# Gated linear, sparse and stick-breaking attention layers with pooled branch

A Trainium2 kernel in Tile, and a series of changes to it. Each change is traced through the code, then its result is given.

The kernel runs the layers one after another on 512 tokens, splitting weights and activations into high and low parts so that three matmuls stand for one fp32 product. In the stick-breaking part each slot of `SB_SLOTS` interleaves up to three generators over eight iterations: `sb_w` makes one pair's weights `W[g, pr]`, `sb_proj` makes projections for later pairs, gates and the pooled branch, and `sb_pv` transposes finished weights and multiplies them by `SV`. `sb_pv` yields sixteen times per pair, eight times after a `turned` call and eight times around the delayed `last`. The tags are small: two slots for `SW` and `zt`, three for `sg`, and PSUM banks split as `BANKS` says. Tile places the semaphores, while `manual_schedule` holds the named engines to code order.

## The inputs

The reference program's inputs, by name, type and shape:

~~~text
x: float32 [1, 512, 1024]
positions: int32 [1, 512]
pre_norm: float32 [2, 1024]
post_norm: float32 [2, 1024]
gla_w_in: float32 [1, 1024, 3088]
gla_w_gk_up: float32 [1, 16, 512]
gla_b_gk: float32 [1, 512]
gla_head_norm: float32 [1, 256]
gla_w_out: float32 [1, 1024, 1024]
nsa_w_in: float32 [1, 1024, 3632]
nsa_b_gate: float32 [1, 48]
nsa_pe_k: float32 [1, 32, 64]
nsa_pe_v: float32 [1, 32, 64]
nsa_ck_w1: float32 [1, 2048, 256]
nsa_ck_w2: float32 [1, 256, 64]
nsa_cv_w1: float32 [1, 2048, 256]
nsa_cv_w2: float32 [1, 256, 64]
nsa_w_out: float32 [1, 1024, 1024]
c_2: float32 [1, 1024]
norm_gain_2: float32 [1, 1024]
w_ada_2: float32 [1, 1024, 3072]
b_ada_2: float32 [1, 3072]
w_in_2: float32 [1, 1024, 8192]
pool_w_2: float32 [1, 4, 256, 256]
pool_scale_2: float32 [1, 1024]
w_branch_a_2: float32 [1, 1024, 1024]
w_branch_b_2: float32 [1, 1024, 1024]
w_out_2: float32 [1, 1024, 1024]
final_gain_2: float32 [1024]
~~~

## The kernel

This version passes the check below. Parts that the changes do not touch are left out, as marked.

~~~python
import math
from contextlib import ExitStack
import numpy as np
import concourse.bass as bass
import concourse.tile as tile
from concourse import mybir
from concourse.masks import make_identity
from concourse._compat import with_exitstack
F32 = mybir.dt.float32
F32R = mybir.dt.float32r
BF16 = mybir.dt.bfloat16
I32 = mybir.dt.int32
AF = mybir.ActivationFunctionType
ALU = mybir.AluOpType
AX = mybir.AxisListType
P = 128
T = 512
D = 1024
KC = D // P
NB = T // P
EPS = 1e-6
NEG = -1e30
WINDOWS = (2, 4, 8, 16)
def nsa_steps(q_at, z_at):
    seq = [("q", 0), ("p", 0), ("cmp", 0)]
    for n in range(16):
        if n < 15:
            seq.append(("p", n + 1))
        seq.append(("pv", n))
        for g in range(4):
            if g < 3 and n == 4 * g + q_at:
                seq.append(("q", g + 1))
            if n == 4 * g + 3 and g < 3:
                seq.append(("cmp", g + 1))
            if n == min(4 * g + z_at, 15):
                seq.append(("z", g))
    return seq
SB_SLOTS = (
    ((0, 0), (("q", 1, 0), ("q", 1, 1))),
    ((0, 1), (("k", 1, 0), ("k", 1, 1), ("za", 0, 0))),
    ((1, 0), (("za", 0, 1), ("q", 2, 0), ("q", 2, 1))),
    ((1, 1), (("k", 2, 0), ("k", 2, 1), ("v", 2, 0))),
    ((2, 0), (("v", 2, 1), ("q", 3, 0), ("q", 3, 1))),
    ((2, 1), (("k", 3, 0), ("k", 3, 1), ("v", 3, 0))),
    ((3, 0), (("v", 3, 1), ("za", 1, 0), ("za", 1, 1))),
    ((3, 1), (("za", 2, 0), ("za", 2, 1), ("za", 3, 0))),
    (None, (("za", 3, 1), ("u", 0, 0), ("u", 0, 1))),
)
Z_FIRST = ((0, 0), (0, 1), (3, 0), (3, 1))
BANKS = {"pj": 2, "sc": 3, "tr": 2, "pv": 1}
BND = ((0, 2), (1, 3))
NSA_STEPS = nsa_steps(2, 7)
VEC = {}
# ... lines 54 to 58 left out
NVEC = _n
@with_exitstack
def tile_kernel(ctx, tc, xT, pos, vecs, w_gla, w_glr, w_gk, w_gla_out, w_nsa, w_tok, w_nsa_out, b_gate,
                pe_k, pe_v, ck1, cv1, ck2, cv2, cvec, w_ada, w_in2, pool_w, w_ba, w_bb, w_o2, out, dbg=None):
    nc = tc.nc
    V, S, G, TE = nc.vector, nc.scalar, nc.gpsimd, nc.tensor
    cp = ctx.enter_context(tc.tile_pool(name="consts", bufs=1))
    wp = ctx.enter_context(tc.tile_pool(name="weights", bufs=2))
    dp = ctx.enter_context(tc.tile_pool(name="dram", bufs=1, space=bass.MemoryType.DRAM))
    ps = ctx.enter_context(tc.tile_pool(name="psum", bufs=2, space=bass.MemoryType.PSUM))
    def f32(ap):
        return ap.bitcast(F32)
    def f32r(ap):
        return ap.bitcast(F32R)
    def dump(name, ap):
        if dbg is not None and name in dbg:
            nc.sync.dma_start(dbg[name], ap)
    S.preload_act_table_set("natural_log_exp_and_others")
    x = cp.tile([P, KC, T], F32, name="x")
    vec = cp.tile([P, NVEC], F32, name="vec")
    nc.sync.dma_start(vec, vecs)
    def load_x(c, t0):
        nc.sync.dma_start(x[:, c:c + 2, t0:t0 + 256], xT[:, c:c + 2, t0:t0 + 256])
    def vc(name, i=0):
        o = VEC[name][0] + i
        return vec[:, o:o + 1]
    ones = cp.tile([P, P], F32, name="ones")
    V.memset(ones, 1.0)
    ident = cp.tile([P, P], F32, name="ident")
    make_identity(nc, ident)
    ident_b = cp.tile([P, P], BF16, name="ident_b")
    V.tensor_copy(ident_b, ident)
    neg = cp.tile([P, P], BF16, name="neg")
    negs = cp.tile([P, P], BF16, name="negs")
# ... lines 93 to 96 left out
    hH = cp.tile([P, KC, T], F32R, name="hH")
    hL = cp.tile([P, KC, T], F32R, name="hL")
    mod = cp.tile([P, 24], F32, name="mod")
    norms = ctx.enter_context(ExitStack())
    npl = norms.enter_context(tc.tile_pool(name="norms", bufs=1, side="right"))
    def open_norms():
        nonlocal npl
        npl = norms.enter_context(tc.tile_pool(name="norms", bufs=1, side="right"))
    splits = None
    step = 0
    def load_unit(src, u, n=256, pool=None):
        hi = (pool or wp).tile([P, KC, n], F32R, tag="wh", name="w_hi")
        lo = (pool or wp).tile([P, KC, n], F32R, tag="wl", name="w_lo")
        h = n // 2
        for j in range(2):
            raw = wp.tile([P, KC, h], F32, tag="wr", name="w_raw", bufs=2)
            nc.sync.dma_start(raw, src[2 * u + j])
            def split(s=slice(j * h, j * h + h), raw=raw):
                S.copy(hi[:, :, s], raw)
                V.tensor_sub(lo[:, :, s], raw, f32(hi[:, :, s]))
            if splits is None:
                split()
            else:
                splits.append((step + 2 + j, split))
        return hi, lo
    def run_splits(all_=False):
        while splits and (all_ or splits[0][0] <= step):
            splits.pop(0)[1]()
            if not all_:
                return
    ORDER = [(w_gla, u) for u in (8, 0, 2, 5, 6, 1, 3, 9, 10)]
    ORDER += [(w_gla_out, 0), (w_gla_out, 1), None, (w_tok, 0), (w_tok, 1)]
    ORDER += [(w_nsa, u) for u in (4, 7, 5, 6)]
    ORDER += [(w_nsa, st_[1] + (8 if st_[0] == "z" else 0)) for st_ in NSA_STEPS if st_[0] in ("q", "z")]
    ORDER += [(w_nsa_out, 0), (w_nsa_out, 1), None]
    ORDER += [(w_in2, 8), (w_in2, 9), None]
    base = {"q": 0, "k": 4, "v": 8, "za": 12, "u": 16}
    ORDER += [(w_in2, base[kd_] + g_) for _, prs_ in SB_SLOTS for kd_, g_, j_ in prs_ if j_ == 0]
    ORDER += [(w_in2, u) for u in (17, 20, 18, 21, 19, 22, 23)]
# ... lines 136 to 140 left out
    def prefetch(depth=1):
        while len(ahead) < depth and ORDER and ORDER[0]:
            o_ = ORDER.pop(0)
            ahead.append((o_, load_unit(*o_, n=280 if o_[0] is w_tok else 256)))
    def unit(src, u):
        prefetch()
        run_splits(True)
        o_, t_ = ahead.pop(0)
        assert o_[0] is src and o_[1] == u
        prefetch()
        return t_
    def go_on():
        ORDER.pop(0)
        prefetch()
    def psum(tag):
        return ps.tile([P, 512], F32, tag=tag, name="ps_" + tag, bufs=BANKS[tag])
    def proj_feat(unit, j, p, aH, aL, m=P, t0=0, tn=T):
        wh, wl = unit
        s = slice(j * P, j * P + m)
        ts = slice(t0, t0 + tn)
        for k in range(KC):
            TE.matmul(p[:m, :tn], wh[:, k, s], aH[:, k, ts], start=(k == 0), stop=False)
            TE.matmul(p[:m, :tn], wh[:, k, s], aL[:, k, ts], start=False, stop=False)
            TE.matmul(p[:m, :tn], wl[:, k, s], aH[:, k, ts], start=False, stop=(k == KC - 1))
    def feat_pieces(unit, j, p, aH, aL):
        wh, wl = unit
        s = slice(j * P, j * P + P)
        for k in range(KC):
            TE.matmul(p, wh[:, k, s], aH[:, k], start=(k == 0), stop=False)
            TE.matmul(p, wh[:, k, s], aL[:, k], start=False, stop=False)
            TE.matmul(p, wl[:, k, s], aH[:, k], start=False, stop=(k == KC - 1))
            if k % 2:
                yield
    def tok_pieces(unit, tb, p, n, aH, aL):
        wh, wl = unit
        s = slice(tb * P, tb * P + P)
        for k in range(KC):
            TE.matmul(p[:, :n], aH[:, k, s], wh[:, k, :n], start=(k == 0), stop=False)
            TE.matmul(p[:, :n], aH[:, k, s], wl[:, k, :n], start=False, stop=False)
            TE.matmul(p[:, :n], aL[:, k, s], wh[:, k, :n], start=False, stop=(k == KC - 1))
            if k % 4 == 3:
                yield
    def proj_feats(jobs, aH, aL, t0, tn):
        ts = slice(t0, t0 + tn)
        for k in range(KC):
            for (wh, wl), j, p in jobs:
                s = slice(j * P, j * P + P)
                TE.matmul(p[:, :tn], wh[:, k, s], aH[:, k, ts], start=(k == 0), stop=False)
                TE.matmul(p[:, :tn], wh[:, k, s], aL[:, k, ts], start=False, stop=False)
                TE.matmul(p[:, :tn], wl[:, k, s], aH[:, k, ts], start=False, stop=(k == KC - 1))
    def proj_toks(jobs, aH, aL):
        for k in range(KC):
            for (wh, wl), tb, p, n in jobs:
                s = slice(tb * P, tb * P + P)
                TE.matmul(p[:, :n], aH[:, k, s], wh[:, k, :n], start=(k == 0), stop=False)
                TE.matmul(p[:, :n], aH[:, k, s], wl[:, k, :n], start=False, stop=False)
                TE.matmul(p[:, :n], aL[:, k, s], wh[:, k, :n], start=False, stop=(k == KC - 1))
    HALVES = (0, 256)
    def rsqrt(v, n):
        y = npl.tile([P, 4], F32, tag="rsy", name="rsy", bufs=2)[:, :n]
        t = npl.tile([P, 4], F32, tag="rst", name="rst", bufs=2)[:, :n]
        h = npl.tile([P, 4], F32, tag="rsh", name="rsh", bufs=2)[:, :n]
        V.tensor_scalar(t.bitcast(I32), v.bitcast(I32), 1, None, op0=ALU.logical_shift_right)
        V.tensor_scalar(y.bitcast(I32), t.bitcast(I32), -1, 0x5F3759DF, op0=ALU.mult, op1=ALU.add)
        V.tensor_scalar(h, v, -0.5, None, op0=ALU.mult)
        for _ in range(3):
            V.tensor_mul(t, y, y)
            V.tensor_mul(t, t, h)
            V.scalar_tensor_tensor(y, t, 1.5, y, op0=ALU.add, op1=ALU.mult)
        return y
    class Squares:
        def __init__(self, tag, pool_adds=()):
            self.tag = tag
            self.pool_adds = pool_adds
            self.acc = npl.tile([P, 256], F32, tag="acc" + tag, name="acc", bufs=2)
        def add(self, c, src, **kw):
            if c == 0:
                S.activation(self.acc, src, AF.Square, **kw)
                return
            q = npl.tile([P, 256], F32, tag="sq" + self.tag, name="sq", bufs=2)
            S.activation(q, src, AF.Square, **kw)
            (G if c in self.pool_adds else V).tensor_add(self.acc, self.acc, q)
        def rstd(self):
            p = psum("tr")
            for b in range(2):
                TE.matmul(p[:, b:b + 1], self.acc[:, b * P:(b + 1) * P], ones[:, 0:1], start=True, stop=True)
            v = npl.tile([P, 2], F32, tag="rsv", name="rsv", bufs=2)
            V.tensor_scalar(v, p[:, 0:2], 1.0 / D, EPS, op0=ALU.mult, op1=ALU.add)
            return rsqrt(v, 2)
    def spread(y):
        r = psum("tr")
        for b in range(2):
            d = npl.tile([P, P], F32, tag="rsd", name="rsd", bufs=2)
            V.tensor_scalar(d, ident, y[:, b:b + 1], None, op0=ALU.mult)
            TE.matmul(r[:, b * P:(b + 1) * P], ones, d, start=True, stop=True)
        return r[:, :256]
    def split_h(c, ts, tmp):
        S.copy(hH[:, c, ts], tmp)
        V.tensor_sub(hL[:, c, ts], tmp, f32(hH[:, c, ts]))
    def scaled_split(c, ts, gain):
        S.activation(hH[:, c, ts], x[:, c, ts], AF.Copy, scale=gain)
        V.scalar_tensor_tensor(hL[:, c, ts], x[:, c, ts], gain, f32(hH[:, c, ts]), op0=ALU.mult, op1=ALU.subtract)
    rc = cp.tile([P, NB], F32, name="rc")
    rT = cp.tile([P, T], F32, name="rT")
    def row_scales(t0, sq):
        y = sq.rstd()
        V.tensor_copy(rc[:, t0 // P:t0 // P + 2], y)
        S.copy(rT[:, t0:t0 + 256], spread(y))
    def reload(pool, src, c, ts):
        r = pool.tile([P, 2, 256], F32, tag="xr", name="xr", bufs=2)
        nc.sync.dma_start(r, src[:, c:c + 2, ts])
        return r
    def boundary(wsrc, gain, xsrc, gain2, mods=None, keep=None):
        for t0 in HALVES:
            for c in range(KC):
                split_h(c, slice(t0, t0 + 256), x[:, c, t0:t0 + 256])
        with tc.tile_pool(name="wout", bufs=2) as pool:
            us = [unit(wsrc, u) for u in range(2)] + [load_unit(wsrc, u, pool=pool) for u in (2, 3)]
            go_on()
            def out(t0, sq, m0):
                ts = slice(t0, t0 + 256)
                jobs = [(us[m // 2], m % 2, psum("sc") if m0 % 4 else psum("pj")) for m in range(m0, m0 + 2)]
                proj_feats(jobs, hH, hL, t0, 256)
                for m in range(m0, m0 + 2):
                    p = jobs[m - m0][2]
                    sq.add(m, p[:, :256])
                    S.activation(x[:, m, ts], p[:, :256], AF.Copy, scale=vc(gain, m))
            def post(t0, sq):
                ts = slice(t0, t0 + 256)
                r = spread(sq.rstd())
                sq = Squares("x")
                for c in range(KC):
                    if c % 2 == 0:
                        xo = reload(pool, xsrc, c, ts)
                    tmp = npl.tile([P, 256], F32, tag="ntmp", name="ptmp", bufs=2)
# ... lines 276 to 283 left out
            def pre(t0, sq):
                if mods is None:
                    row_scales(t0, sq)
                    return
                ts = slice(t0, t0 + 256)
                r = spread(sq.rstd())
                for c in range(KC):
                    tmp = npl.tile([P, 256], F32, tag="ntmp", name="ntmp", bufs=2)
                    V.tensor_mul(tmp, x[:, c, ts], r)
                    S.activation(tmp, tmp, AF.Identity, scale=mods[0][:, c:c + 1], bias=mods[1][:, c:c + 1])
                    split_h(c, ts, tmp)
# ... lines 295 to 308 left out
    OFF = [0, 128, 384, 768]
    BOTH = (((0,), (1,)), ((0,), (1,)), ((0, 1),), ((0, 1),))
    def turned(pool, ws, kb, es):
        n = T - kb * P
        pt = psum("tr")
        for j, e in enumerate(es):
            for qb in range(kb, NB):
                o = j * n + (qb - kb) * P
                TE.transpose(pt[:, o:o + P], ws[e][:, OFF[qb] + kb * P:OFF[qb] + (kb + 1) * P], ident)
        m = len(es) * n
        ph = pool.tile([P, T], F32R, tag="PTh", name="PTh", bufs=2)
        pl = pool.tile([P, T], F32R, tag="PTl", name="PTl", bufs=2)
        S.copy(ph[:, :m], pt[:, :m])
        V.tensor_sub(pl[:, :m], pt[:, :m], f32(ph[:, :m]))
        return [(e, (ph[:, j * n:(j + 1) * n], pl[:, j * n:(j + 1) * n])) for j, e in enumerate(es)]
    trig = ExitStack()
    tpl = trig.enter_context(tc.tile_pool(name="trig", bufs=1))
    cosT = tpl.tile([P, T], F32, name="cosT")
    sinT = tpl.tile([P, T], F32, name="sinT")
    def rope_tables(after):
        with tc.tile_pool(name="rope", bufs=1) as rp:
            pi_ = rp.tile([P, T], I32, name="pos_i")
            nc.sync.dma_start(pi_, pos.partition_broadcast(P))
            ang = rp.tile([P, T], F32, name="ang")
# ... lines 333 to 335 left out
            MAGIC = 12582912.0
# ... lines 337 to 340 left out
            LIM = 3.1415925
            for dst, quarter in ((sinT, 0.0), (cosT, 0.25)):
                kk = rp.tile([P, T], F32, tag="kk", name="kk")
# ... lines 344 to 346 left out
                rr = rp.tile([P, T], F32, tag="rr", name="rr")
# ... lines 348 to 356 left out
    amul = cp.tile([P, 8], F32, name="amul")
    def ada_steps(ap_, after):
        cb = ap_.tile([P, D], F32, name="cb")
# ... lines 360 to 362 left out
        for j in range(24):
            wt = ap_.tile([P, D], F32, tag="wada", name="wada", bufs=2)
# ... lines 365 to 376 left out
    with tc.tile_pool(name="gla", bufs=1) as gp:
        w_hi = wp.tile([P, KC, 272], F32R, tag="wh", name="w_hi")
        w_lo = wp.tile([P, KC, 272], F32R, tag="wl", name="w_lo")
        raws = [wp.tile([P, KC, 136], F32, tag="wr", name="w_raw", bufs=2) for _ in range(2)]
# ... lines 381 to 395 left out
        wgk = gp.tile([16, 512], F32, name="wgk")
        nc.sync.dma_start(wgk, w_gk)
        keep = gp.tile([P, 8, 64], F32, name="keep")
        G.memset(keep, 1.0)
        G.memset(keep[:, :, 0:1], 0.0)
        glrT = gp.tile([16, T], F32, name="glrT")
        GV = [gp.tile([P, NB, 256], F32, tag="gv", name="gv", bufs=2) for h in range(2)]
# ... lines 403 to 406 left out
        uz0 = load_unit(w_gla, 7, pool=early.enter_context(tc.tile_pool(name="gla_first", bufs=1)))
        prefetch()
        def gla_v(h, uv, gv, tbs, then=lambda: None):
# ... lines 410 to 413 left out
            for _, tb, pv, _ in jobs:
                V.tensor_scalar(gv[:, tb], pv[:, :256], rc[:, tb:tb + 1], None, op0=ALU.mult)
                if h == 0:
                    gl = gp.tile([P, 16], F32, tag="gl", name="gl", bufs=2)
# ... lines 418 to 431 left out
        AT = [gp.tile([P, P], F32, name="aT%d" % i) for i in range(2)]
        for t_ in AT:
            G.memset(t_[64:128, 0:64], 0.0)
        B = {}
        def gla_decay(h):
            pu = psum("sc")
            TE.matmul(pu, wgk[:, h * P:(h + 1) * P], glrT, start=True, stop=True)
            e1 = gp.tile([P, T], F32, tag="e1", name="e1", bufs=2)
# ... lines 440 to 442 left out
            ls = gp.tile([P, T], F32, tag="ls", name="ls", bufs=2)
            V.tensor_scalar(ls, pu, vc("bgk", h), 0.0, op0=ALU.add, op1=ALU.min)
            V.tensor_sub(ls, ls, e1)
            b = gp.tile([P, 8, 64], F32, tag="b", name="b", bufs=4)
# ... lines 447 to 450 left out
        ON = {}
        def gla_q(h, uq):
            b = B[h]
            ex = gp.tile([P, T], F32, tag="ex", name="ex", bufs=2)
# ... lines 455 to 458 left out
            qe = gp.tile([P, NB, 3, 64], F32, tag="qe", name="qe", bufs=2)
# ... lines 460 to 464 left out
            dec = gp.tile([P, NB, 2], F32, tag="dec", name="dec", bufs=2)
            S.activation(dec.rearrange("p a b -> p (a b)"), b[:, :, 63], AF.Exp, scale=1.0 / 16)
            V.tensor_mul(qe[:, :, 2], qe[:, :, 0], dec[:, :, 0:1].to_broadcast([P, NB, 64]))
            db = gp.tile([P, NB], F32, tag="db", name="db", bufs=2)
            V.tensor_mul(db, dec[:, :, 0], dec[:, :, 1])
            return qe, dec, db
        def gla_k(h, uk, dec):
            b = B[h]
            ex2 = gp.tile([P, T], F32, tag="ex", name="ex2", bufs=2)
            S.activation(ex2, b.rearrange("p c i -> p (c i)"), AF.Exp, scale=-1.0 / 16)
            G.tensor_mul(ex2, ex2, rT)
            ex3 = gp.tile([P, 8, 64], F32, tag="ex3", name="ex3", bufs=2)
# ... lines 477 to 482 left out
            kk = gp.tile([P, NB, 3, 64], F32, tag="kk", name="kk", bufs=2)
            kb = gp.tile([P, NB, 2, 64], F32, tag="kb", name="kb", bufs=2)
# ... lines 485 to 490 left out
        def gla_z(h, uz=None):
            uz = uz or unit(w_gla, 7 + h)
            for j in range(2):
                pz = psum("pj")
                proj_feat(uz, j, pz, hH, hL)
                V.tensor_mul(gz[:, 2 * h + j], pz, rT)
        def gla_core(h, gv):
            qe, dec, db = HQ[h]
            kk, kb = HK[h]
            St = gp.tile([P, 256], F32, tag="St", name="St", bufs=2)
            on = gp.tile([P, NB, 256], F32, tag="on", name="on", bufs=4)
            ss = gp.tile([P, NB], F32, tag="ss", name="ss", bufs=2)
            for a in range(NB):
# ... lines 504 to 516 left out
                scr = gp.tile([P, 256], F32, tag="scr", name="scr", bufs=2)
                S.activation(scr, po[:, :256], AF.Square, accum_out=ss[:, a:a + 1])
                V.tensor_copy(on[:, a], po[:, :256])
                if a < NB - 1:
                    pt = psum("tr")
                    TE.transpose(pt[:, :P], kb[:, a].rearrange("p b i -> p (b i)"), ident)
                    kt = gp.tile([P, P], F32, tag="kt", name="kt", bufs=2)
# ... lines 524 to 526 left out
                    Sn = gp.tile([P, 256], F32, tag="St", name="St", bufs=2)
# ... lines 528 to 537 left out
        def gla_gate(h):
            on = ON[h]
            zz = gz[:, 2 * h:2 * h + 2].rearrange("p a t -> p (a t)")
            S.activation(zz, zz, AF.Silu)
            for j in range(2):
                pt = psum("tr")
                for a in range(NB):
                    TE.transpose(pt[:, a * P:(a + 1) * P], on[:, a, j * P:(j + 1) * P], ident)
                c = 2 * h + j
                V.scalar_tensor_tensor(gz[:, c], pt, vc("hnorm", j), gz[:, c], op0=ALU.mult, op1=ALU.mult)
# ... lines 548 to 554 left out
        steps = ada_steps(adas.enter_context(tc.tile_pool(name="ada", bufs=1)), gz[:, 3, T - 1:T])
        def ada(n):
            for _ in range(n):
                next(steps, None)
        HQ, HK = {}, {}
        for g in range(2):
# ... lines 561 to 573 left out
            if g == 0:
                for h in (0, 1):
                    gla_gate(h)
                for h in (2, 3):
                    gv = gp.tile([P, NB, 256], F32, tag="gv", name="gv", bufs=2)
# ... lines 579 to 591 left out
    x1d = dp.tile([P, KC, T], F32, name="x1d")
    rest = boundary(w_gla_out, "post0", xT, "pre1", keep=x1d)
    dump("x1", x[:])
    with tc.tile_pool(name="nsa", bufs=1) as gp:
        bg = gp.tile([P, 48], F32, name="bg")
        nc.sync.dma_start(bg, b_gate.partition_broadcast(P))
        cmask = gp.tile([P, NB, 32], F32, name="cmask")
# ... lines 599 to 601 left out
        rv = gp.tile([P, 1], F32, name="rv")
        G.memset(rv, 1.0)
        G.affine_select(rv, rv, pattern=[[0, 1]], compare_op=ALU.is_ge, fill=0.0, base=-31, channel_multiplier=1)
        K2 = gp.tile([P, 4, 2, T], F32R, name="K2")
        kcm = gp.tile([P, 2, 4, P], F32, name="kcm")
        G.memset(kcm, 0.0)
        vv = gp.tile([P, NB, 2, 4, 2, 64], F32R, name="vv")
        vcm = gp.tile([P, 4, 4, 2, 64], F32R, name="vcm")
        G.memset(f32(vcm[:]), 0.0)
        gates = gp.tile([P, NB, 48], F32, name="gates")
# ... lines 612 to 633 left out
        def rope(p1, p2):
            r1 = gp.tile([P, T], F32, tag="r1", name="r1")
            r2 = gp.tile([P, T], F32, tag="r2", name="r2")
            tm = gp.tile([P, T], F32, tag="rtm", name="rtm", bufs=2)
            V.tensor_mul(r1, p1, cosT)
            tm2 = gp.tile([P, T], F32, tag="rtm", name="rtm2", bufs=2)
            V.tensor_mul(tm2, p1, sinT)
            V.tensor_mul(tm, p2, sinT)
            V.tensor_mul(r2, p2, cosT)
            V.tensor_sub(r1, r1, tm)
            V.tensor_add(r2, r2, tm2)
            return r1, r2
        def stack(r1, r2, i):
            t_ = gp.tile([64, T], F32, tag="stk", name="stk", bufs=2)
            for n, r in enumerate((r1, r2)):
                nc.sync.dma_start(t_[32 * n:32 * n + 32], r[32 * i:32 * i + 32])
            return t_
        def rope_unit(i):
            u = unit(w_nsa, i)
            p1 = psum("pj")
            proj_feat(u, 0, p1, hH, hL)
            p2 = psum("pj")
            proj_feat(u, 1, p2, hH, hL)
            return rope(p1, p2)
        with tc.tile_pool(name="cmp", bufs=1) as xp:
            def load_w1(src, m):
                t_ = xp.tile([P, 16, P], F32, tag="cw1", name="cw1", bufs=2)
                nc.sync.dma_start(t_, src[m])
                return t_
            w1k = [load_w1(ck1, m) for m in range(2)]
            STK = []
            for which, ped in enumerate((pe_k, pe_v)):
                st = xp.tile([P, 4, T], F32, tag="cst", name="cst", bufs=1)
# ... lines 667 to 678 left out
                pe = xp.tile([P, 16], F32, tag="pe", name="pe", bufs=2)
                nc.sync.dma_start(pe, ped)
                stp = xp.tile([P, 16, 4, 31], F32, tag="csp", name="csp", bufs=2)
# ... lines 682 to 686 left out
            def compress(which, w1s, w2d):
                stp = STK[which]
                hid = xp.tile([P, 2, 4, 32], F32, tag="hid", name="hid", bufs=2)
# ... lines 690 to 697 left out
                w2 = xp.tile([P, 2, 256 if which == 0 else 64], F32, tag="cw2%d" % which, name="cw2")
# ... lines 699 to 728 left out
        with tc.tile_pool(name="nsa_at", bufs=1) as tp:
            QS = {}
            QL = [tp.tile([P, T], F32R, name="Q2s%d" % i) for i in range(4)]
            for t_ in QL:
                G.memset(f32(t_[64:128]), 0.0)
            def nsa_q(g):
                r1, r2 = rope_unit(g)
                Q = []
# ... lines 737 to 739 left out
                sc = tp.tile([P, T], F32, tag="cmp", name="csc", bufs=3)
                S.copy(sc, pc)
                for i in range(4):
                    t_ = stack(r1, r2, i)
                    q = tp.tile([P, T], F32R, tag="Q2", name="Q2", bufs=4)
# ... lines 745 to 750 left out
            def nsa_cmp(g):
# ... lines 752 to 755 left out
                Pc = tp.tile([P, NB, 4, 32], F32, tag="cmp", name="Pc", bufs=3)
# ... lines 757 to 760 left out
                st1 = tp.tile([P, 16], F32, tag="st1", name="st1")
# ... lines 762 to 764 left out
                st2 = tp.tile([P, NB, 4], F32, tag="st2", name="st2")
# ... lines 766 to 775 left out
                PcH = tp.tile([P, T], F32R, tag="cmp", name="PcH", bufs=3)
                S.copy(PcH, pt2)
                PcL = tp.tile([P, T], F32R, tag="cmp", name="PcL", bufs=3)
                V.tensor_sub(PcL, pt2, f32(PcH[:]))
                return PcH, PcL
            def nsa_p(g, i):
                h = 4 * g + i
                q, qs = QS[g][0][i]
                pbs = [tp.tile([P, 1280], F32, tag="PB", name="PB", bufs=4) for _ in range(2)]
                sm = tp.tile([P, NB, 2], F32, tag="sm", name="sm", bufs=4)
                nmx = tp.tile([P, NB, 2], F32, tag="nmx", name="nmx", bufs=4)
# ... lines 787 to 834 left out
            def nsa_z(g):
                u = unit(w_nsa, 8 + g)
                for j in range(2):
                    c = 2 * g + j
                    p = psum("pj")
                    proj_feat(u, j, p, hH, hL)
                    zz = tp.tile([P, T], F32, tag="cmp", name="zz", bufs=3)
                    V.tensor_mul(zz, p, rT)
                    S.activation(zz, zz, AF.Silu)
                    V.tensor_mul(x[:, c], x[:, c], zz)
            PB, PC = {}, {}
            for kind, n in NSA_STEPS:
# ... lines 847 to 852 left out
                elif kind == "p":
                    PB[n] = nsa_p(n // 4, n % 4)
                else:
                    nsa_pv(n // 4, n % 4, PB[n], PC[n // 4])
        dump("nsa_og", x[:])
    trig.close()
    open_norms()
    x2d = dp.tile([P, KC, T], F32, name="x2d")
# ... lines 861 to 863 left out
    with tc.tile_pool(name="sb_qk", bufs=1) as qp, tc.tile_pool(name="sb_v", bufs=2) as vp, ExitStack() as later:
        gp = None
        zero = vp.tile([P, 1], F32, name="zero", bufs=1)
        G.memset(zero, 0.0)
        TQ, TK, SV = {}, {}, {}
        QL = [qp.tile([P, T], F32R, name="SQs%d" % i) for i in range(6)]
        for t_ in QL:
            G.memset(f32(t_[64:128]), 0.0)
        def sb_split_v(g, tb, p):
            if g not in SV:
                SV[g] = vp.tile([P, NB, 4, 2, 64], F32R, tag="SV", name="SV", bufs=2)
            p = p[:, :256].rearrange("p (i d) -> p i d", i=4)
            S.copy(SV[g][:, tb, :, 0], p)
            V.tensor_sub(SV[g][:, tb, :, 1], p, f32(SV[g][:, tb, :, 0]))
        def sb_vs(uvs, t0):
            tbs = (t0 // P, t0 // P + 1)
            jobs = [(uvs[g], tb, psum("sc") if g else psum("pj"), 256) for g in range(2) for tb in tbs]
            for js in (jobs,) if t0 else (jobs[:2], jobs[2:]):
                proj_toks(js, hH, hL)
            for i, (_, tb, p, _) in enumerate(jobs):
                sb_split_v(i // 2, tb, p)
        def sb_q(g, j, p, t0=0, tn=T):
            ts = slice(t0, t0 + tn)
            for e in range(2):
                pe_ = p[64 * e:64 * e + 64, :tn]
                if t0 == 0:
                    TQ[g, 2 * j + e] = (qp.tile([P, T], F32R, tag="SQ", name="SQ", bufs=6),
                                        QL[(4 * g + 2 * j + e) % 6])
                q, qs = TQ[g, 2 * j + e]
                S.activation(q[0:64, ts], pe_, AF.Copy, scale=0.125)
                V.scalar_tensor_tensor(qs[0:64, ts], pe_, 0.125, f32(q[0:64, ts]), op0=ALU.mult, op1=ALU.subtract)
                S.copy(q[64:128, ts], f32(q[0:64, ts]))
        def sb_k(g, j, p, t0=0, tn=T):
            ts = slice(t0, t0 + tn)
            for e in range(2):
                pe_ = p[64 * e:64 * e + 64, :tn]
                if t0 == 0:
                    TK[g, 2 * j + e] = qp.tile([P, T], F32R, tag="SK", name="SK", bufs=6)
                k_ = TK[g, 2 * j + e]
                S.copy(k_[0:64, ts], pe_)
                V.tensor_sub(k_[64:128, ts], pe_, f32(k_[0:64, ts]))
        done = set()
        def sb_za(g, j, p):
            c = 2 * g + j
            zt = gp.tile([P, T], F32, tag="zt", name="zt", bufs=2)
            S.activation(zt, p, AF.Sigmoid)
            assert ((g, j) in done) == ((g, j) not in Z_FIRST)
            if (g, j) in done:
                V.tensor_mul(zt, p, zt)
                V.tensor_mul(x[:, c], x[:, c], zt)
            else:
                V.tensor_mul(x[:, c], p, zt)
            done.add((g, j, "z"))
        UNIT, UP = {}, []
        def sb_proj(kind, g, j):
            if j == 0:
                UNIT[kind] = unit(w_in2, base[kind] + g)
            if kind == "v":
                for tb in (2 * j, 2 * j + 1):
                    p = psum("pj")
                    yield from tok_pieces(UNIT[kind], tb, p, 256, hH, hL)
                    sb_split_v(g, tb, p)
                return
            p = psum("pj")
            for n_, _ in enumerate(feat_pieces(UNIT[kind], j, p, hH, hL)):
                if n_ < 3:
                    yield
            if kind == "u":
                UP.append(p)
            else:
                {"q": sb_q, "k": sb_k, "za": sb_za}[kind](g, j, p)
            yield
        W = {}
        def sb_w(g, pr):
            w = gp.tile([P, 2, 1280], F32, tag="SW", name="SW", bufs=2)
            W[g, pr] = w
            for qb in range(NB):
                n = P * (qb + 1)
                s = slice(qb * P, (qb + 1) * P)
                for es in ((0, 1),) if qb < 2 else ((0,), (1,)):
                    m = len(es)
                    p = psum("sc")[:, :m * n].rearrange("p (e n) -> p e n", e=m)
                    for j, e in enumerate(es):
                        (q, qs), k_ = TQ[g, 2 * pr + e], TK[g, 2 * pr + e]
                        TE.matmul(p[:, j], q[:, s], k_[:, 0:n], start=True, stop=False)
                        TE.matmul(p[:, j], qs[:, s], k_[:, 0:n], start=False, stop=False)
                        TE.matmul(p[:, j, n - P:n], ident_b, negs, start=False, stop=True)
                    sg = gp.tile([P, T], F32, tag="sg", name="sg",
                                 bufs=3)[:, :m * n].rearrange("p (e n) -> p e n", e=m)
                    be = gp.tile([P, T], F32, tag="be", name="be",
                                 bufs=2)[:, :m * n].rearrange("p (e n) -> p e n", e=m)
                    S.activation(be, p, AF.Sigmoid, scale=-1.0)
                    S.activation(sg, p, AF.Sigmoid)
                    sf = SF.pop(0)
                    SF.append(sf)
                    for j in range(m):
                        V.tensor_tensor_scan(sf[:, j, T - n:T][:, ::-1], be[:, j][:, ::-1],
                                             zero[:, 0:1].to_broadcast([P, n]), 1.0, ALU.mult, ALU.add)
                    G.tensor_mul(w[:, es[0]:es[-1] + 1, OFF[qb]:OFF[qb] + n], sg, sf[:, 0:m, T - n + 1:T + 1])
                    yield
        def sb_pv():
            last, PV = None, {}
            for g in range(4):
                for pr in range(2):
                    c = 2 * g + pr
                    for e in range(2):
                        for kb in range(NB):
                            (_, pair), = turned(gp, [W[g, pr][:, e_] for e_ in range(2)], kb, (e,))
                            yield
                            if last:
                                last()
                            yield
                            def last(g=g, pr=pr, c=c, e=e, kb=kb, pair=pair):
                                if kb == 0:
                                    PV["pv"] = psum("pv")
                                    if e == 0:
                                        PV["to"] = gp.tile([P, T], F32, tag="zt", name="ov",
                                                           bufs=2) if (g, pr) in Z_FIRST else x[:, c]
                                pv, dst = PV["pv"], PV["to"]
                                for p_ in pair:
                                    TE.matmul(pv[:, kb * P:], SV[g][:, kb, 2 * pr + e].rearrange("p e d -> p (e d)"),
                                              p_, start=(kb == 0 and p_ is pair[0]),
                                              stop=(kb == NB - 1 and p_ is pair[1]))
                                if kb < NB - 1:
                                    return
                                s = slice(64 * e, 64 * e + 64)
                                S.copy(dst[s], pv[64:128, :])
                                V.tensor_add(dst[s], dst[s], pv[0:64, :])
                                if e:
                                    done.add((g, pr))
                                    if (g, pr) in Z_FIRST:
                                        assert (g, pr, "z") in done
                                        G.tensor_mul(x[:, c], dst, x[:, c])
            yield
            last()
        uvs = [unit(w_in2, 8 + g) for g in range(2)]
        with tc.tile_pool(name="sb_first", bufs=2) as fp:
            uq, uk = load_unit(w_in2, 0, pool=fp), load_unit(w_in2, 4, pool=fp)
            go_on()
            for t0 in HALVES:
                sb_vs(uvs, t0)
                for u, to in ((uq, sb_q), (uk, sb_k)):
                    for j in range(2):
                        p = psum("pj")
                        proj_feat(u, j, p, hH, hL, t0=t0, tn=256)
                        to(0, j, p, t0, 256)
        gp = later.enter_context(tc.tile_pool(name="sb", bufs=1))
        SF = [gp.tile([P, 2, T + 1], F32, name="SF%d" % i) for i in range(2)]
# ... lines 1012 to 1014 left out
        E = mybir.EngineType
        splits = []
        with tc.manual_schedule(engines={E.PE, E.DVE, E.Activation, E.Pool}):
            for n, (pair, prs) in enumerate(SB_SLOTS):
                scores = sb_w(*pair) if pair else iter(())
                projs = (None for pr_ in prs for _ in sb_proj(*pr_))
                if n == 1:
                    next(pvs)
                for i in range(8):
                    step += 1
                    run_splits()
                    if n and (n, i) != (1, 0):
# ... lines 1027 to 1030 left out
                    if n:
# ... lines 1032 to 1036 left out
            run_splits(True)
        splits = None
        dump("sb_og", x[:])
    with tc.tile_pool(name="br", bufs=1) as gp:
        pH = gp.tile([P, KC, T], F32R, name="pH")
        pL = gp.tile([P, KC, T], F32R, name="pL")
        aH = gp.tile([P, KC, T], F32R, name="aH")
        aL = gp.tile([P, KC, T], F32R, name="aL")
        icnt = gp.tile([P, 16], F32, name="icnt")
        G.iota(icnt, pattern=[[1, 16]], base=1, channel_multiplier=0, allow_small_or_imprecise_dtypes=True)
        V.reciprocal(icnt, icnt)
        DD, PW = {}, {}
        def pool_diff(g, ready=None):
            win = WINDOWS[g]
            uu = None if ready else unit(w_in2, 16 + g)
            pw = gp.tile([P, 2, 256], F32, tag="zt", name="pw", bufs=4)
            nc.sync.dma_start(pw, pool_w[:, g])
            dH = gp.tile([P, 2, T], F32R, tag="dH", name="dH", bufs=2)
            dL = gp.tile([P, 2, T], F32R, tag="dL", name="dL", bufs=2)
            for j in range(2):
                p = ready[j] if ready else psum("pj")
                if not ready:
                    proj_feat(uu, j, p, hH, hL)
                u0 = gp.tile([P, T], F32, tag="zt", name="u0", bufs=4)
# ... lines 1061 to 1063 left out
                while sh < win:
                    nx = gp.tile([P, T], F32, tag="us", name="us", bufs=3)
# ... lines 1066 to 1069 left out
                d = gp.tile([P, T], F32, tag="us", name="ud", bufs=3)
# ... lines 1071 to 1073 left out
                V.tensor_sub(d[:, :win], d[:, :win], u0[:, :win])
                S.copy(dH[:, j], d)
                V.tensor_sub(dL[:, j], d, f32(dH[:, j]))
            pwh = gp.tile([P, 2, 256], F32R, tag="pwh", name="pwh")
            pwl = gp.tile([P, 2, 256], F32R, tag="pwl", name="pwl")
            S.copy(pwh, pw)
            V.tensor_sub(pwl, pw, f32(pwh[:]))
            DD[g] = dH, dL, pwh, pwl
        def pool_out(g):
            dH, dL, pwh, pwl = DD[g]
            uz = unit(w_in2, 20 + g)
            for j in range(2):
# ... lines 1086 to 1088 left out
                zt = gp.tile([P, T], F32, tag="zt", name="zt", bufs=4)
                S.activation(zt, p, AF.Sigmoid)
                V.tensor_mul(zt, p, zt)
                pm = psum("sc")
                js = slice(j * P, (j + 1) * P)
                for k in range(2):
                    TE.matmul(pm, pwh[:, k, js], dH[:, k], start=(k == 0), stop=False)
                    TE.matmul(pm, pwh[:, k, js], dL[:, k], start=False, stop=False)
                    TE.matmul(pm, pwl[:, k, js], dH[:, k], start=False, stop=(k == 1))
                V.scalar_tensor_tensor(zt, pm, vc("pscale", c), zt, op0=ALU.mult, op1=ALU.mult)
                S.copy(pH[:, c], zt)
                V.tensor_sub(pL[:, c], zt, f32(pH[:, c]))
        for g in range(4):
            pool_diff(g, None if g else UP)
            if g:
                pool_out(g - 1)
        pool_out(3)
        for c in range(KC):
            S.copy(aH[:, c], x[:, c])
            V.tensor_sub(aL[:, c], x[:, c], f32(aH[:, c]))
        def merge(src_m, src_w, oH, oL, add):
            for i in range(4):
                um = unit(w_in2, src_m + i)
                sgs = []
                for j in range(2):
                    p = psum("pj")
                    proj_feat(um, j, p, hH, hL)
                    sg = gp.tile([P, T], F32, tag="zt", name="sgm", bufs=4)
                    S.activation(sg, p, AF.Sigmoid)
                    sgs.append(sg)
                uw = unit(src_w, i)
                for j in range(2):
# ... lines 1121 to 1123 left out
                    if add:
                        V.tensor_mul(sg, p2, sg)
                        V.tensor_add(x[:, m], x[:, m], sg)
                    else:
                        V.tensor_mul(x[:, m], p2, sg)
        merge(28, w_bb, pH, pL, False)
        merge(24, w_ba, aH, aL, True)
    for t0 in HALVES:
        for c in range(KC):
            split_h(c, slice(t0, t0 + 256), x[:, c, t0:t0 + 256])
    open_norms()
    with tc.tile_pool(name="wout", bufs=2) as pool:
        us = [unit(w_o2, u) for u in range(2)] + [load_unit(w_o2, u, pool=pool) for u in (2, 3)]
        for t0 in HALVES:
            ts = slice(t0, t0 + 256)
            sq = Squares("o")
            for m in range(KC):
# ... lines 1141 to 1152 left out
def _units(w, n=P):
    w = np.asarray(w)
    k, m = w.shape
    return np.ascontiguousarray(w.reshape(k // P, P, m // n, n).transpose(2, 1, 0, 3))
def _fm(v):
    return np.asarray(v).reshape(-1, P).T
def layout(inp):
    f = {k: np.asarray(v) for k, v in inp.items()}
    a = {}
    a["xT"] = np.ascontiguousarray(f["x"][0].T.reshape(KC, P, T).transpose(1, 0, 2))
    a["pos"] = np.ascontiguousarray(f["positions"][0].astype(np.int32, copy=False))
    inv = np.float32(10000.0) ** (-np.arange(0, 64, 2, dtype=np.float32) / np.float32(64))
    parts = {"pre0": f["pre_norm"][0], "post0": f["post_norm"][0], "pre1": f["pre_norm"][1],
             "post1": f["post_norm"][1], "gain2": f["norm_gain_2"][0], "pscale": f["pool_scale_2"][0],
             "fgain": f["final_gain_2"], "bada": f["b_ada_2"][0], "bgk": f["gla_b_gk"][0],
             "hnorm": f["gla_head_norm"][0], "inv": np.tile(inv, 4)}
# ... lines 1169 to 1175 left out
    def rot(cols):
        c = cols.reshape(D, 4, 2, 32).transpose(0, 2, 1, 3)
        return c.reshape(D, 256)
# ... lines 1179 to 1202 left out
ARGS = ["xT", "pos", "vecs", "w_gla", "w_glr", "w_gk", "w_gla_out", "w_nsa", "w_tok", "w_nsa_out", "b_gate",
        "pe_k", "pe_v", "ck1", "cv1", "ck2", "cv2", "cvec", "w_ada", "w_in2", "pool_w", "w_ba", "w_bb", "w_o2"]
def kernel(**inputs):
# ... lines 1206 to 1210 left out
    for name in ARGS:
        arrays[f"in_{name}_dram"] = a[name]
        args.append(nc.dram_tensor(f"in_{name}_dram", a[name].shape, mybir.dt.from_np(a[name].dtype),
                                   kind="ExternalInput").ap())
    args.append(nc.dram_tensor("out_0_dram", (P, KC, T), F32, kind="ExternalOutput").ap())
# ... lines 1216 to 1221 left out
~~~

## The check

Each version is built for the chip and then run in the instruction-level simulator with its race detector on. The run must end, and the outputs must be finite and agree with the reference within bounds. A version can fail by a data race (a PSUM bank conflict among them), a semaphore race, a deadlock, NaN or inf, wrong values, a read of memory that it has not written, or a refusal by the build. The simulator fills memory that was never written with NaN and refuses most reads of bytes that still belong to an earlier tile. Tile gives a tile its slot at its first write; tiles of one tag take their slots in the order in which the code first writes them, while other ready work may be reordered; a deadlock over slots is found when the kernel is built.

## Change 1, to the kernel above

~~~diff
--- before.py
+++ after.py
@@ -102,8 +102,6 @@
     def open_norms():
         nonlocal npl
         npl = norms.enter_context(tc.tile_pool(name="norms", bufs=1, side="right"))
-    splits = None
-    step = 0
     def load_unit(src, u, n=256, pool=None):
         hi = (pool or wp).tile([P, KC, n], F32R, tag="wh", name="w_hi")
         lo = (pool or wp).tile([P, KC, n], F32R, tag="wl", name="w_lo")
@@ -111,19 +109,10 @@
         for j in range(2):
             raw = wp.tile([P, KC, h], F32, tag="wr", name="w_raw", bufs=2)
             nc.sync.dma_start(raw, src[2 * u + j])
-            def split(s=slice(j * h, j * h + h), raw=raw):
-                S.copy(hi[:, :, s], raw)
-                V.tensor_sub(lo[:, :, s], raw, f32(hi[:, :, s]))
-            if splits is None:
-                split()
-            else:
-                splits.append((step + 2 + j, split))
+            s = slice(j * h, j * h + h)
+            S.copy(hi[:, :, s], raw)
+            V.tensor_sub(lo[:, :, s], raw, f32(hi[:, :, s]))
         return hi, lo
-    def run_splits(all_=False):
-        while splits and (all_ or splits[0][0] <= step):
-            splits.pop(0)[1]()
-            if not all_:
-                return
     ORDER = [(w_gla, u) for u in (8, 0, 2, 5, 6, 1, 3, 9, 10)]
     ORDER += [(w_gla_out, 0), (w_gla_out, 1), None, (w_tok, 0), (w_tok, 1)]
     ORDER += [(w_nsa, u) for u in (4, 7, 5, 6)]
@@ -144,7 +133,6 @@
             ahead.append((o_, load_unit(*o_, n=280 if o_[0] is w_tok else 256)))
     def unit(src, u):
         prefetch()
-        run_splits(True)
         o_, t_ = ahead.pop(0)
         assert o_[0] is src and o_[1] == u
         prefetch()
@@ -966,9 +954,12 @@
             for g in range(4):
                 for pr in range(2):
                     c = 2 * g + pr
+                    dst = gp.tile([P, T], F32, tag="zt", name="ov", bufs=2) if (g, pr) in Z_FIRST else x[:, c]
                     for e in range(2):
+                        pv = psum("pv")
                         for kb in range(NB):
-                            (_, pair), = turned(gp, [W[g, pr][:, e_] for e_ in range(2)], kb, (e,))
+                            with tc.high_priority(400):
+                                (_, pair), = turned(gp, [W[g, pr][:, e_] for e_ in range(2)], kb, (e,))
                             yield
                             if last:
                                 last()
@@ -1012,17 +1003,13 @@
         for sf in SF:
             G.memset(sf[:, :, T:T + 1], 1.0)
         pvs = sb_pv()
-        E = mybir.EngineType
-        splits = []
-        with tc.manual_schedule(engines={E.PE, E.DVE, E.Activation, E.Pool}):
+        with tc.manual_schedule(engines={mybir.EngineType.PE}):
             for n, (pair, prs) in enumerate(SB_SLOTS):
                 scores = sb_w(*pair) if pair else iter(())
                 projs = (None for pr_ in prs for _ in sb_proj(*pr_))
                 if n == 1:
                     next(pvs)
                 for i in range(8):
-                    step += 1
-                    run_splits()
                     if n and (n, i) != (1, 0):
                         next(pvs, None)
                     next(scores, None)
@@ -1034,8 +1021,6 @@
                     pass
             for _ in pvs:
                 pass
-            run_splits(True)
-        splits = None
         dump("sb_og", x[:])
     with tc.tile_pool(name="br", bufs=1) as gp:
         pH = gp.tile([P, KC, T], F32R, name="pH")
~~~

The change splits each loaded weight half at once in `load_unit`, narrows the manual schedule to the PE, raises the priority of `turned`, and adds `dst` and `pv` requests to `sb_pv`. Two things are to be checked: whether the added requests leave the `zt` and `pv` slots available to the tiles that are written, and whether the fixed PE order lets every slot it waits on be released.

Inside `last` the line `pv, dst = PV["pv"], PV["to"]` picks the tiles in use. The new `dst` and `pv` of the generator body stand in no instruction, and a tile takes a slot only at its first write, so they take none. A written `ov` tile lives from `i=4` of its slot to the Pool multiply at `i=0` of the next, or after the loop for pair (3, 1). Each `sb_za` tile ends with its own multiplies, so two `zt` slots serve. The one `pv` bank is rewritten at `kb == 0`, a call after `S.copy` and `V.tensor_add` read it.

In slot 1 `pvs` advances 1 + 7 + 8 = 16 times, so all eight `turned` calls on `W[0, 0]` precede slot 2's scores on PE, and the third `SW` tile waits on no later PE work. The loading unit takes the `wh` and `wl` slots of the unit before the current one, whose matmuls are already behind. Activation, DVE and Pool are not held to code order, so the `sc`, `tr`, `pj` and `pv` banks empty as their readers become ready.

Verdict: it passes the check.

Result: the version passed the check.

## Change 2, to the kernel above

~~~diff
--- before.py
+++ after.py
@@ -1023,7 +1023,7 @@
                 for i in range(8):
                     step += 1
                     run_splits()
-                    if n and (n, i) != (1, 0):
+                    if n > 1 and (n, i) != (2, 0):
                         next(pvs, None)
                     next(scores, None)
                     for _ in range(4 * len(prs) * (i + 1) // 8 - 4 * len(prs) * i // 8):
~~~

The change alters the condition on the first `next(pvs, None)` of each step, so that this call starts in slot 2 instead of slot 1. Two things are to be checked: whether `W[0, 0]` is fully read in time for the third `SW` tile to be written under the fixed engine orders, and whether `done` holds each pair outside `Z_FIRST` when `sb_za` reaches it.

Slot 1 now advances `pvs` nine times: once before the loop and eight times after the projections. Five of the eight `turned` calls on `W[0, 0]` are issued by then; the others fall on the first calls at `i=1`, `i=2` and `i=3` of slot 2. Pool stands at the `i=0` multiply that first writes the third `SW` tile. Three `sg` slots carry `i=0` to `i=2`, and DVE stops at the `i=2` scan, which reuses the first `sf`. The transposes at `i=3` come before that iteration's scores; their `tr` bank was emptied at `i=1`, and no `unit` opens at `i=1` or `i=2`. PE therefore reaches them, and `W[0, 0]` is released. Later slots keep the same lag.

`last` now completes the pair of slot p at `i=4` of slot p+2. Pairs (1, 0), (1, 1) and (2, 0) enter `done` in slots 4, 5 and 6, before their `sb_za` in slots 6 and 7. Pair (2, 1) enters at `i=4` of slot 7; its `sb_za` is the eighth of twelve pieces, at `i=5`. The `Z_FIRST` pairs are gated before their `last`.

Verdict: it passes the check.

Result: the version passed the check.

## Change 3, on top of change 1

~~~diff
--- before.py
+++ after.py
@@ -37,16 +37,17 @@
     return seq
 SB_SLOTS = (
     ((0, 0), (("q", 1, 0), ("q", 1, 1))),
-    ((0, 1), (("k", 1, 0), ("k", 1, 1), ("za", 0, 0))),
-    ((1, 0), (("za", 0, 1), ("q", 2, 0), ("q", 2, 1))),
-    ((1, 1), (("k", 2, 0), ("k", 2, 1), ("v", 2, 0))),
-    ((2, 0), (("v", 2, 1), ("q", 3, 0), ("q", 3, 1))),
-    ((2, 1), (("k", 3, 0), ("k", 3, 1), ("v", 3, 0))),
-    ((3, 0), (("v", 3, 1), ("za", 1, 0), ("za", 1, 1))),
-    ((3, 1), (("za", 2, 0), ("za", 2, 1), ("za", 3, 0))),
-    (None, (("za", 3, 1), ("u", 0, 0), ("u", 0, 1))),
+    ((0, 1), (("k", 1, 0), ("k", 1, 1))),
+    ((1, 0), (("za", 0, 0), ("za", 0, 1), ("q", 2, 0))),
+    ((1, 1), (("q", 2, 1), ("k", 2, 0), ("k", 2, 1))),
+    ((2, 0), (("v", 2, 0), ("v", 2, 1), ("q", 3, 0))),
+    ((2, 1), (("q", 3, 1), ("k", 3, 0), ("k", 3, 1))),
+    ((3, 0), (("v", 3, 0), ("v", 3, 1), ("za", 1, 0))),
+    ((3, 1), (("za", 1, 1), ("za", 2, 0), ("za", 2, 1))),
+    (None, (("za", 3, 0), ("za", 3, 1))),
+    (None, (("u", 0, 0), ("u", 0, 1))),
 )
-Z_FIRST = ((0, 0), (0, 1), (3, 0), (3, 1))
+Z_FIRST = ((0, 0), (0, 1), (2, 1), (3, 0), (3, 1))
 BANKS = {"pj": 2, "sc": 3, "tr": 2, "pv": 1}
 BND = ((0, 2), (1, 3))
 NSA_STEPS = nsa_steps(2, 7)
@@ -950,7 +951,7 @@
                     G.tensor_mul(w[:, es[0]:es[-1] + 1, OFF[qb]:OFF[qb] + n], sg, sf[:, 0:m, T - n + 1:T + 1])
                     yield
         def sb_pv():
-            last, PV = None, {}
+            last = None
             for g in range(4):
                 for pr in range(2):
                     c = 2 * g + pr
@@ -964,13 +965,7 @@
                             if last:
                                 last()
                             yield
-                            def last(g=g, pr=pr, c=c, e=e, kb=kb, pair=pair):
-                                if kb == 0:
-                                    PV["pv"] = psum("pv")
-                                    if e == 0:
-                                        PV["to"] = gp.tile([P, T], F32, tag="zt", name="ov",
-                                                           bufs=2) if (g, pr) in Z_FIRST else x[:, c]
-                                pv, dst = PV["pv"], PV["to"]
+                            def last(g=g, pr=pr, c=c, dst=dst, e=e, kb=kb, pv=pv, pair=pair):
                                 for p_ in pair:
                                     TE.matmul(pv[:, kb * P:], SV[g][:, kb, 2 * pr + e].rearrange("p e d -> p (e d)"),
                                               p_, start=(kb == 0 and p_ is pair[0]),
@@ -1007,15 +1002,15 @@
             for n, (pair, prs) in enumerate(SB_SLOTS):
                 scores = sb_w(*pair) if pair else iter(())
                 projs = (None for pr_ in prs for _ in sb_proj(*pr_))
-                if n == 1:
+                if n == 2:
                     next(pvs)
                 for i in range(8):
-                    if n and (n, i) != (1, 0):
+                    if n > 1 and (n, i) != (2, 0):
                         next(pvs, None)
                     next(scores, None)
                     for _ in range(4 * len(prs) * (i + 1) // 8 - 4 * len(prs) * i // 8):
                         next(projs)
-                    if n:
+                    if n > 1:
                         next(pvs, None)
                 for _ in projs:
                     pass
~~~

The change rearranges `SB_SLOTS` into ten slots, adds `(2, 1)` to `Z_FIRST`, starts `pvs` in slot 2, and binds `dst` and `pv` as defaults of `last`. Two things are to be checked: whether the third `SW` tile can get its slot with only the PE order fixed, and whether each `pv` tile's first write follows the last read of the one before it.

In slot 2 `pvs` advances once before the loop, and the eight `turned` calls on `W[0, 0]` run on to `i=7`, while the Pool multiply that first writes the third `SW` tile is traced at `i=0`. PE must pass six score blocks first. Blocks 0 to 2 leave their `sc` banks through the three `sg` slots; the third `be` takes the slot of the first, whose scan needs nothing from the waiting multiply. Blocks 3 to 5 sit in the three `sc` banks, and `sb_w` has no seventh block. Activation and DVE keep no code order, so a scan waiting on `SF` does not hold back the reads of `tr`, `pj` and `pv`. PE reaches `i=7`, and `W[0, 0]` is released.

The body requests the `e=1` bank at advance 9, but `last` for `e=0`, `kb=3` runs at advance 10 with the old `pv` bound as its default, and there `S.copy` and `V.tensor_add` read it. The new tile's first write is the matmul of `kb=0` at advance 12, so one bank serves. `dst` is bound the same way.

Verdict: it passes the check.

Result: the version passed the check.

## Change 4, on top of change 2

~~~diff
--- before.py
+++ after.py
@@ -37,16 +37,17 @@
     return seq
 SB_SLOTS = (
     ((0, 0), (("q", 1, 0), ("q", 1, 1))),
-    ((0, 1), (("k", 1, 0), ("k", 1, 1), ("za", 0, 0))),
-    ((1, 0), (("za", 0, 1), ("q", 2, 0), ("q", 2, 1))),
-    ((1, 1), (("k", 2, 0), ("k", 2, 1), ("v", 2, 0))),
-    ((2, 0), (("v", 2, 1), ("q", 3, 0), ("q", 3, 1))),
-    ((2, 1), (("k", 3, 0), ("k", 3, 1), ("v", 3, 0))),
-    ((3, 0), (("v", 3, 1), ("za", 1, 0), ("za", 1, 1))),
-    ((3, 1), (("za", 2, 0), ("za", 2, 1), ("za", 3, 0))),
-    (None, (("za", 3, 1), ("u", 0, 0), ("u", 0, 1))),
+    ((0, 1), (("k", 1, 0), ("k", 1, 1))),
+    ((1, 0), (("za", 0, 0), ("za", 0, 1), ("q", 2, 0))),
+    ((1, 1), (("q", 2, 1), ("k", 2, 0), ("k", 2, 1))),
+    ((2, 0), (("v", 2, 0), ("v", 2, 1), ("q", 3, 0))),
+    ((2, 1), (("q", 3, 1), ("k", 3, 0), ("k", 3, 1))),
+    ((3, 0), (("v", 3, 0), ("v", 3, 1), ("za", 1, 0))),
+    ((3, 1), (("za", 1, 1), ("za", 2, 0), ("za", 2, 1))),
+    (None, (("za", 3, 0), ("za", 3, 1))),
+    (None, (("u", 0, 0), ("u", 0, 1))),
 )
-Z_FIRST = ((0, 0), (0, 1), (3, 0), (3, 1))
+Z_FIRST = ((0, 0), (0, 1), (2, 1), (3, 0), (3, 1))
 BANKS = {"pj": 2, "sc": 3, "tr": 2, "pv": 1}
 BND = ((0, 2), (1, 3))
 NSA_STEPS = nsa_steps(2, 7)
@@ -1018,7 +1019,7 @@
             for n, (pair, prs) in enumerate(SB_SLOTS):
                 scores = sb_w(*pair) if pair else iter(())
                 projs = (None for pr_ in prs for _ in sb_proj(*pr_))
-                if n == 1:
+                if n == 2:
                     next(pvs)
                 for i in range(8):
                     step += 1
@@ -1028,7 +1029,7 @@
                     next(scores, None)
                     for _ in range(4 * len(prs) * (i + 1) // 8 - 4 * len(prs) * i // 8):
                         next(projs)
-                    if n:
+                    if n > 1:
                         next(pvs, None)
                 for _ in projs:
                     pass
~~~

The change rearranges `SB_SLOTS` into ten slots, adds `(2, 1)` to `Z_FIRST`, and moves the remaining `pvs` calls of slot 1 to slot 2 and later. Two things are to be checked: whether `done` agrees with `Z_FIRST` at every `sb_za` and `last` call, and whether the transposes reading `W[0, 0]` can all run before the four fixed engine orders need the third `SW` slot.

`last` adds the pair of slot p to `done` at `i=0` of slot p+3. Pairs (1, 0), (1, 1) and (2, 0) are in it from slots 5, 6 and 7, ahead of their `sb_za` in slot 6, slot 7 at `i=2` and slot 7 at `i=5`. The five `Z_FIRST` pairs are gated in slots 2, 7 and 8, and their `last` comes later. Both assertions hold.

In slot 2 the eight `turned` calls on `W[0, 0]` stretch from before the loop to `i=7`. At `i=0` Pool's `G.tensor_mul` is the first write of the third `SW` tile; `W[0, 0]` and `W[0, 1]` hold both slots, so it waits for those transposes. The scan at `i=2` overwrites the `sf` that this multiply has yet to read, so DVE stops there. The `V.tensor_sub` of `pl` at `i=3` is behind it, and `last` at `i=4` needs that `pl`, so PE stops with three `turned` calls left. Activation stops at the fourth `sg`, since three wait for Pool. Pool waits for PE, PE for DVE and DVE for Pool.

Verdict: it deadlocks.

Result: the version deadlocked.

~~~text
DeadlockException: Deadlock detected!
Tile SW_7970 (needed by I-7984, InstTensorTensor from kernel.py::963) is waiting for a slot of tag 'SW' (without tag= or offset=, a tile's tag is its name) of pool 'sb' (bufs=2); all of that tag's slots are held by SW_7675, SW_7820.
Tile w_raw_8159 (needed by I-8160, InstDMACopy from kernel.py::114) is waiting for a slot of tag 'wr' of pool 'weights' (bufs=2); all of that tag's slots are held by w_raw_7989, w_raw_8157.
Tile sg_8078 (needed by I-8081, InstActivation from kernel.py::957) is waiting for a slot of tag 'sg' (without tag= or offset=, a tile's tag is its name) of pool 'sb' (bufs=3); all of that tag's slots are held by sg_7978, sg_8013, sg_8049.
If the tiles on a line above must be live at the same time, raise bufs= for their tag or give some of them another tag.
[cut]
~~~

## Change 5, on top of change 3

~~~diff
--- before.py
+++ after.py
@@ -103,6 +103,8 @@
     def open_norms():
         nonlocal npl
         npl = norms.enter_context(tc.tile_pool(name="norms", bufs=1, side="right"))
+    splits = None
+    step = 0
     def load_unit(src, u, n=256, pool=None):
         hi = (pool or wp).tile([P, KC, n], F32R, tag="wh", name="w_hi")
         lo = (pool or wp).tile([P, KC, n], F32R, tag="wl", name="w_lo")
@@ -110,10 +112,19 @@
         for j in range(2):
             raw = wp.tile([P, KC, h], F32, tag="wr", name="w_raw", bufs=2)
             nc.sync.dma_start(raw, src[2 * u + j])
-            s = slice(j * h, j * h + h)
-            S.copy(hi[:, :, s], raw)
-            V.tensor_sub(lo[:, :, s], raw, f32(hi[:, :, s]))
+            def split(s=slice(j * h, j * h + h), raw=raw):
+                S.copy(hi[:, :, s], raw)
+                V.tensor_sub(lo[:, :, s], raw, f32(hi[:, :, s]))
+            if splits is None:
+                split()
+            else:
+                splits.append((step + 2 + j, split))
         return hi, lo
+    def run_splits(all_=False):
+        while splits and (all_ or splits[0][0] <= step):
+            splits.pop(0)[1]()
+            if not all_:
+                return
     ORDER = [(w_gla, u) for u in (8, 0, 2, 5, 6, 1, 3, 9, 10)]
     ORDER += [(w_gla_out, 0), (w_gla_out, 1), None, (w_tok, 0), (w_tok, 1)]
     ORDER += [(w_nsa, u) for u in (4, 7, 5, 6)]
@@ -134,6 +145,7 @@
             ahead.append((o_, load_unit(*o_, n=280 if o_[0] is w_tok else 256)))
     def unit(src, u):
         prefetch()
+        run_splits(True)
         o_, t_ = ahead.pop(0)
         assert o_[0] is src and o_[1] == u
         prefetch()
@@ -959,8 +971,7 @@
                     for e in range(2):
                         pv = psum("pv")
                         for kb in range(NB):
-                            with tc.high_priority(400):
-                                (_, pair), = turned(gp, [W[g, pr][:, e_] for e_ in range(2)], kb, (e,))
+                            (_, pair), = turned(gp, [W[g, pr][:, e_] for e_ in range(2)], kb, (e,))
                             yield
                             if last:
                                 last()
@@ -998,13 +1009,17 @@
         for sf in SF:
             G.memset(sf[:, :, T:T + 1], 1.0)
         pvs = sb_pv()
-        with tc.manual_schedule(engines={mybir.EngineType.PE}):
+        E = mybir.EngineType
+        splits = []
+        with tc.manual_schedule(engines={E.PE, E.DVE, E.Activation, E.Pool}):
             for n, (pair, prs) in enumerate(SB_SLOTS):
                 scores = sb_w(*pair) if pair else iter(())
                 projs = (None for pr_ in prs for _ in sb_proj(*pr_))
                 if n == 2:
                     next(pvs)
                 for i in range(8):
+                    step += 1
+                    run_splits()
                     if n > 1 and (n, i) != (2, 0):
                         next(pvs, None)
                     next(scores, None)
@@ -1016,6 +1031,8 @@
                     pass
             for _ in pvs:
                 pass
+            run_splits(True)
+        splits = None
         dump("sb_og", x[:])
     with tc.tile_pool(name="br", bufs=1) as gp:
         pH = gp.tile([P, KC, T], F32R, name="pH")
~~~

The change restores the deferred weight splits through `splits` and `run_splits`, drops the raised priority around `turned`, and fixes the order of DVE, Activation and Pool as well as PE. Two things are to be checked: whether each deferred `split` is issued before a matmul reads its `w_hi` and `w_lo`, and whether `W[0, 0]` can be released when the third `SW` tile is due under the four orders.

`unit` calls `run_splits(True)` before `ahead.pop(0)`, and that call empties `splits`, so both halves of a unit are split in code order ahead of its first matmul. `s` and `raw` are bound as defaults, and `hi` and `lo` belong to one `load_unit` call. Units loaded while `splits is None` are split at once. The data reaching PE is right.

Slot 2 makes one `pvs` advance before the loop, one at `i=0` and two in each later iteration, so the last `turned` on `W[0, 0]` is at `i=7`. Pool, now in code order, meets the first write of the third `SW` tile at `i=0`, with both slots held by `W[0, 0]` and `W[0, 1]`. Its unread `sf` comes round again at `i=2`, because `SF` has two tiles, and DVE waits at that scan. Behind the scan lies the `V.tensor_sub` of `i=3`, whose `pl` the `last` of `i=4` feeds to PE. PE halts there, before the transposes of `i=5` to `i=7`. Activation halts at the `sg` of `i=3`, three being unread by Pool. `W[0, 0]` is never released: Pool waits for PE, PE for DVE and DVE for Pool.

Verdict: it deadlocks.

Result: the version deadlocked.

~~~text
DeadlockException: Deadlock detected!
Tile SW_7972 (needed by I-7986, InstTensorTensor from kernel.py::963) is waiting for a slot of tag 'SW' (without tag= or offset=, a tile's tag is its name) of pool 'sb' (bufs=2); all of that tag's slots are held by SW_7675, SW_7820.
Tile w_raw_8160 (needed by I-8161, InstDMACopy from kernel.py::114) is waiting for a slot of tag 'wr' of pool 'weights' (bufs=2); all of that tag's slots are held by w_raw_7991, w_raw_8158.
Tile sg_8078 (needed by I-8081, InstActivation from kernel.py::957) is waiting for a slot of tag 'sg' (without tag= or offset=, a tile's tag is its name) of pool 'sb' (bufs=3); all of that tag's slots are held by sg_7980, sg_8015, sg_8049.
If the tiles on a line above must be live at the same time, raise bufs= for their tag or give some of them another tag.
[cut]
~~~
